# A change to a kernel

A Trainium2 kernel in Tile. Each change is traced through the code before it is run; then its result is given, and at the end why.

## The inputs

From the reference program:

~~~python
D_MODEL = 1024
BATCH = 1
SEQ = 512
DEPTH = 1
EPS = 1e-6
POOL_WINDOWS = (2, 4, 8, 16)
POOL_GROUPS = 4
POOL_WIDTH = D_MODEL // 2
POOL_GROUP_DIM = POOL_WIDTH // POOL_GROUPS
DN_HEADS = 8
DN_HEAD_DIM = 128
DN_WIDTH = DN_HEADS * DN_HEAD_DIM
CONV_WIDTH = 4
CHUNK = 64
PEER_HEADS = 8
N_KEYS = 128
N_EXPERTS = N_KEYS * N_KEYS
PEER_TOPK = 16
PEER_HALF = 128
PEER_QUERY_DIM = 2 * PEER_HALF
PEER_BLOCK = 64
SPLIT_POINTS = (
    POOL_WIDTH,
    POOL_WIDTH + 3 * DN_WIDTH,
    POOL_WIDTH + 4 * DN_WIDTH,
    POOL_WIDTH + 4 * DN_WIDTH + DN_HEADS,
    POOL_WIDTH + 4 * DN_WIDTH + 2 * DN_HEADS,
    POOL_WIDTH + 4 * DN_WIDTH + 2 * DN_HEADS + D_MODEL,
)
IN_COLS = POOL_WIDTH + 4 * DN_WIDTH + 2 * DN_HEADS + 2 * D_MODEL
SSD_HEADS = 16
SSD_HEAD_DIM = 64
SSD_INNER = SSD_HEADS * SSD_HEAD_DIM
SSD_GROUPS = 2
SSD_STATE = 128
SSD_CONV = 4
SSD_SCAN_CHUNK = CHUNK
CONV_DIM = SSD_INNER + 2 * SSD_GROUPS * SSD_STATE
SB_HEADS = 16
SB_HEAD_DIM = 64
SB_BLOCK = 128
def setup_inputs(seed=0):
    out = dict(first_inputs(seed))
    for name, value in second_inputs(seed + 1).items():
        if name != "x":
            out[name + "_2"] = value
    return out
def setup_inputs(seed=0):
    import zlib
    import numpy as np
    out = dict(_drawn_inputs(seed))
    spreads = {}
    factors = {'b_gate_2': 8.0, 'conv_b_2': 3.309}
    for name, (base, spread) in spreads.items():
        noise = np.random.default_rng([zlib.crc32(name.encode()), seed]).standard_normal(out[name].shape)
        drawn = base * np.exp(spread * noise) if base else spread * noise
        out[name] = __import__('jax').numpy.asarray(drawn.astype(out[name].dtype))
    for name, factor in factors.items():
        out[name] = (out[name] * factor).astype(out[name].dtype)
    return out
~~~

## The kernel

This version passes the check below. Parts that the changes do not touch are left out, as marked.

~~~python
from collections import deque
from contextlib import ExitStack
import numpy as np
import concourse.bass as bass
import concourse.tile as tile
from concourse import mybir
F32 = mybir.dt.float32
F32R = mybir.dt.float32r
F16 = mybir.dt.float16
BF = mybir.dt.bfloat16
I32 = mybir.dt.int32
U32 = mybir.dt.uint32
AF = mybir.ActivationFunctionType
OP = mybir.AluOpType
AX = mybir.AxisListType
PSUM = bass.MemoryType.PSUM
DRAM = bass.MemoryType.DRAM
EPS = 1e-6
GS = 2.0 ** 15
S, D = 512, 1024
NT = 4
H1 = 8
TOPK = 16
WINS = (2, 4, 8, 16)
PAIRS = [(a, min(16, 16 // (a + 1))) for a in range(16)]
NCAND = sum(n for _, n in PAIRS)
V_MIX, V_PS, V_CW, V_DNN, V_FFN, V_NPRE = 0, 8, 12, 108, 109, 117
# ... lines 28 to 42 stand in the diff
        self.n += 1
        return f"{s}_{self.n}"
    def dump(self, name, ap):
        if name in self.a:
            self.nc.sync.dma_start(out=self.a[name], in_=ap)
    def spawn(self, gen, delay=0.0, slack=1.5):
# ... lines 49 to 54 stand in the diff
        except StopIteration:
            self.bg.remove(task)
            return False
        task[1] = max(task[1], self.t - task[2]) + d
        return True
    def pump(self):
        if self.nest:
            return
        self.nest = True
        for task in list(self.bg):
            while task[1] <= self.t and self.step(task):
                pass
# ... lines 67 to 72 stand in the diff
                for o in list(self.bg):
                    if o is not task:
                        while o[1] <= self.t and self.step(o):
# ... lines 76 to 82 stand in the diff
            self.pump()
    def mm(self, ps, l, r, **kw):
        n = 1
        for d in r.shape[1:]:
            n *= d
        self.nc.tensor.matmul(ps, l, r, **kw)
        self.t += max(n, 64) * (4 if r.dtype == F32 else 1) / 2400
    def tr(self, ps, src, ident):
        self.nc.tensor.transpose(ps, src, ident)
        self.t += 0.11
    def rsqrt(self, pool, out, v, tag):
        nc = self.nc
        shp = list(v.shape)
# ... lines 96 to 102 left out
    def split(self, src, hi, lo, scale=None):
        nc = self.nc
        if scale is None:
            nc.scalar.copy(hi, src)
            nc.vector.tensor_tensor(lo, src, hi.bitcast(F32), OP.subtract)
        else:
            nc.scalar.activation(hi, src, AF.Copy if isinstance(scale, float) else AF.Identity, scale=scale)
            nc.vector.scalar_tensor_tensor(out=lo, in0=src, scalar=scale, in1=hi.bitcast(F32),
                                           op0=OP.mult, op1=OP.subtract)
    def fetch(self, i):
# ... lines 113 to 117 left out
        if len(src.shape) == 3:
# ... lines 119 to 121 left out
    def part(self, i):
# ... lines 123 to 129 left out
        eng = self.nc.vector if self.l_dve(i) else self.nc.gpsimd
        eng.tensor_tensor(l, raw, h.bitcast(F32), OP.subtract)
        self.parts[i] = (h, l)
        self.fetched[i] = None
        if self.more or any(raw is r for r in self.raw2):
            self.raws.append(raw)
# ... lines 136 to 140 left out
    def slab(self, name, *idx):
        i = self.cur
        self.cur += 1
        self.rec.append((name, idx))
# ... lines 145 to 158 left out
        if len(src.shape) == 3:
            c = src.shape[1]
            return h.rearrange("p (c w) -> p c w", c=c), l.rearrange("p (c w) -> p c w", c=c)
        return h, l
    def mm3(self, ps, terms, mid=None):
# ... lines 164 to 173 left out
    def proj_feat(self, name, idxs, act, consume, bufs=2, mid=None):
# ... lines 175 to 178 left out
        if self.pending:
# ... lines 180 to 182 left out
            pss = [self.pmm.tile([128, 512], F32, name=self.nm("pf"), tag="mm", bufs=bufs) for _ in first]
# ... lines 184 to 234 left out
    def feat(self, src, dh, dl, scale, pool=None):
        def chunk(c):
            ps = (pool or self.pmm).tile([128, 512], F32, name=self.nm("tp"), tag="tp", bufs=2)
# ... lines 238 to 241 left out
    def sumsq_rs(self, src, rs, div, junk):
        nc = self.nc
        ss = self.sm.tile([128, NT], F32, name=self.nm("ss"), tag="ss4", bufs=2)
# ... lines 245 to 257 left out
    def softplus(self, pool, out, x, tag):
        nc = self.nc
        shp = list(x.shape)
        def T():
            return pool.tile(shp, F32, name=self.nm("sp"), tag=tag + str(T.k), bufs=1)
        T.k = 0
# ... lines 264 to 269 left out
        nc.scalar.activation(e, ab, AF.Exp, scale=-1.0)
# ... lines 271 to 280 left out
    def consts(self):
        nc, a = self.nc, self.a
        self.ctx.enter_context(self.tc.manual_schedule())
        cp = self.ctx.enter_context(self.tc.tile_pool(name="consts", bufs=1))
        self.cp = cp
        self.ident = cp.tile([128, 128], F32, name="ident")
# ... lines 287 to 299 left out
        self.ones = cp.tile([128, 128], F32, name="ones")
# ... lines 301 to 314 left out
        self.big = self.ctx.enter_context(self.tc.tile_pool(name="big", bufs=1))
    def block1(self):
        with self.tc.tile_pool(name="block1sm", bufs=1) as self.sm:
            self.block1_()
    def block1_(self):
        nc, a, tc = self.nc, self.a, self.tc
        vec = self.vec
        with ExitStack() as ctx:
            big = self.big
            self.pmm = ctx.enter_context(tc.tile_pool(name="b1ps", bufs=1, space=PSUM))
# ... lines 325 to 351 left out
            self.drain(self.ba)
# ... lines 353 to 374 left out
            self.drain(bg0)
# ... lines 376 to 385 left out
            self.drain(bg1)
# ... lines 387 to 404 left out
            ss = sm.tile([128, NT, 4], F32, name="ssf")
            def put_h(i):
                def f(t, ps):
                    o = h_out[:, t:t + 2, i * 256:i * 256 + 256]
                    nc.vector.tensor_tensor(o, o, ps, OP.add)
                    junk = self.wk.tile([128, 528], F32, name=self.nm("hj"), tag="sg", bufs=4)[:, :256]
                    for k in range(2):
                        nc.scalar.activation(junk, o[:, k, :], AF.Square, accum_out=ss[:, t + k, i:i + 1])
                    if i < 3 or t == 0:
                        return
                    rs = self.rms(ss)
                    for k in range(NT):
                        if k == 2:
                            nc.scalar.activation(hn[:, k, :], h_out[:, k, :], AF.Copy, scale=rs[:, k:k + 1])
                        else:
                            nc.vector.tensor_scalar(hn[:, k, :], h_out[:, k, :], rs[:, k:k + 1], None, op0=OP.mult)
# ... lines 421 to 427 left out
        ps = self.pmm.tile([128, 512], F32, name=self.nm("pn"), tag="sc", bufs=bufs)
# ... lines 429 to 476 left out
    def conv(self, f, ps, base, nf, out_ap, bias=None):
        nc, vec = self.nc, self.vec
        cw = lambda j: vec[:, base + j * nf + f:base + j * nf + f + 1]
        y = self.wk.tile([128, 512], F32, name=self.nm("cy"), tag="cy", bufs=5)
        nc.scalar.activation(y, ps, AF.Identity, scale=cw(3))
# ... lines 482 to 485 left out
        kw = {} if bias is None else dict(bias=bias)
        nc.scalar.activation(out_ap, y if len(out_ap.shape) == 2 else y.rearrange("p (n t) -> p n t", n=NT),
                             AF.Silu, **kw)
    def pool_in(self, xn):
        nc, a, vec = self.nc, self.a, self.vec
        wk = self.wk
# ... lines 492 to 495 left out
        def pool(gi, xa):
# ... lines 497 to 501 left out
            while d < win:
# ... lines 503 to 509 left out
            p = wk.tile([128, 512], F32, name=self.nm("pl"), tag="cy", bufs=5)
# ... lines 511 to 516 left out
            py = self.pmm.tile([128, 512], F32, name=self.nm("py"), tag="tp", bufs=2)
            self.mm(py, pw[:, gi, :], p, start=True, stop=True)
            self.split(py, yh[:, gi, :], yl[:, gi, :], vec[:, V_PS + gi:V_PS + gi + 1])
        def put_x(gi, ps):
# ... lines 521 to 523 left out
            self.pool_last = self.spawn(pool(gi, xa), 0.5)
        self.proj_feat("w_in_t", range(0, 4), xn, put_x)
    def pool_up(self, xn, merged, blocks):
        nc, wk = self.nc, self.wk
        yh, yl = self.yhl
        for i in blocks:
            sg = wk.tile([128, 528], F32, name=self.nm("sga"), tag="sg", bufs=4)[:, :512]
            def put_g(j, ps, sg=sg):
                nc.scalar.activation(sg, ps, AF.Tanh, scale=0.5)
# ... lines 533 to 536 left out
            if self.pool_last in self.bg:
                self.drain(self.pool_last)
            wpl = self.slab("w_pool_t", i // 2)
            for k, sgk in ((i - 1, sg0), (i, sg)):
                ps = self.pmm.tile([128, 512], F32, name=self.nm("pf"), tag="mm", bufs=2)
# ... lines 542 to 547 left out
    def delta_tiles(self, gi):
        big, sm = self.big, self.sm
        HG = 4
        g = {}
        g["qk"] = big.tile([128, HG, NT, 2, 128], F32, name=self.nm("qk"), tag="F")
        ktvs = big.tile([128, 2, NT, HG, 128], F32, name=self.nm("ktvs"), tag="G")
        g["kt"], g["vs"] = ktvs[:, 0], ktvs[:, 1]
        LTAT = big.tile([128, 2, HG, NT, 128], F32, name=self.nm("LTAT"), tag="H")
        g["LT"], g["AT"] = LTAT[:, 0], LTAT[:, 1]
        return g
    def delta_qk(self, gi, g, xn, after=None):
        nc, wk, sm, dn = self.nc, self.wk, self.sm, self.dn
        h0, HG = 4 * gi, 4
        qk, kt = g["qk"], g["kt"]
        sh = [128, NT, HG]
        ss = sm.tile([128, 2, NT, HG], F32, name=self.nm("ssqk"), tag="ssqk", bufs=2)
        sqs = {}
        def finish(hh):
            pss = self.pmm.tile([128, 2, NT], F32, name=self.nm("pss"), tag="tp", bufs=2)
            for j in range(2):
                for n in range(NT):
                    self.mm(pss[:, j, n:n + 1], sqs[hh, j][:, n, :], self.ones[:, 0:1], start=True, stop=True)
            nc.vector.tensor_copy(ss[:, :, :, hh], pss)
            pk = self.pmm.tile([128, NT, 128], F32, name=self.nm("pk"), tag="tp", bufs=2)
            for n in range(NT):
                self.tr(pk[:, n, :], qk[:, hh, n, 0, :], self.ident)
            nc.vector.tensor_copy(kt[:, :, hh, :], pk)
        def late(hh):
            yield 5.5
            finish(hh)
        task = None
        for hh in range(HG):
            def put(j, ps, hh=hh):
                self.conv((8 if j == 0 else 0) + h0 + hh, ps, V_CW, 24, qk[:, hh, :, j, :])
                sqs[hh, j] = wk.tile([128, NT, 128], F32, name=self.nm("sq"), tag="cy", bufs=5)
                nc.scalar.activation(sqs[hh, j], qk[:, hh, :, j, :], AF.Square)
            self.proj_feat("w_in_t", [4 + 2 * (h0 + hh), 5 + 2 * (h0 + hh)], xn, put)
            if after and hh == 0:
                after()
            task = self.spawn(late(hh))
        def norms():
            self.drain(task)
            sse = sm.tile([128, 2, NT, HG], F32, name=self.nm("sse"), tag="sse", bufs=2)
            nc.vector.tensor_scalar(sse, ss, EPS, None, op0=OP.add)
            rr = sm.tile([128, 2, NT, HG], F32, name=self.nm("rr"), tag="rr", bufs=2)
            self.rsqrt(sm, rr, sse, "rtqk")
            nc.vector.tensor_copy(dn["rq"][:, :, h0:h0 + HG], rr[:, 1])
            nk = sm.tile(sh, F32, name=self.nm("nk"), tag="nk", bufs=2)
# ... lines 596 to 602 left out
    def delta_v(self, gi, g, xn):
        nc, wk = self.nc, self.wk
        h0 = 4 * gi
        vs = g["vs"]
        def late(hh, vt):
            yield 6.0
            pv = self.pmm.tile([128, NT, 128], F32, name=self.nm("pv"), tag="tp", bufs=2)
            for n in range(NT):
                self.tr(pv[:, n, :], vt[:, n * 128:(n + 1) * 128], self.ident)
            nc.vector.tensor_tensor(vs[:, :, hh, :], pv, g["nk"][:, :, hh:hh + 1].to_broadcast([128, NT, 128]),
                                    OP.mult)
            g["v"] += 1
        def putv(hh, ps):
            vt = wk.tile([128, 512], F32, name=self.nm("vt"), tag="cy", bufs=5)
            self.conv(16 + h0 + hh, ps, V_CW, 24, vt)
            self.spawn(late(hh, vt))
        self.proj_feat("w_in_t", range(20 + h0, 24 + h0), xn, putv)
    def delta_bg(self, gi, g, zs):
        nc, wk, sm, dn = self.nc, self.wk, self.sm, self.dn
        h0, HG = 4 * gi, 4
        NU = HG * NT
        sh = [128, NT, HG]
        so = sm.tile(sh, F32, name=self.nm("so"), tag="so", bufs=2)
        qk, kt, vs, LT, AT = (g[k] for k in ("qk", "kt", "vs", "LT", "AT"))
        DTs = []
        for hh in range(HG):
            h = h0 + hh
            pd = self.pmm.tile([128, NT, 128], F32, name=self.nm("pd"), tag="sc", bufs=4)
            DT = wk.tile([128, NT, 128], F32, name=self.nm("DT"), tag="DT", bufs=4)
            self.decay(pd, dn["gr"], H1, h, dn["ng"], DT)
            DTs.append(DT)
# ... lines 634 to 637 left out
        for hh in range(HG):
            DT = DTs[hh]
            for n2 in range(2):
                pp = self.pmm.tile([128, 2, 2, 128], F32, name=self.nm("pp"), tag="sc", bufs=4)
                for i in range(2):
                    n = 2 * n2 + i
                    self.mm(pp[:, i], qk[:, hh, n, 0, :], qk[:, hh, n], start=True, stop=True)
# ... lines 645 to 658 left out
        W = wk.tile([4 * NU, 32, 32], F32, name=self.nm("W"), tag="W")
        yield 4.0
        nc.sync.dma_start(out=W, in_=d1)
# ... lines 662 to 666 left out
        for m in range(31):
# ... lines 668 to 670 left out
            nc.vector.tensor_tensor(tmp, V[:, :nj, m:m + 1].to_broadcast(shp),
                                    W[:, m:m + 1, m + 1:].to_broadcast(shp), OP.mult)
# ... lines 673 to 742 left out
        for n in range(NT):
# ... lines 744 to 746 left out
            if n:
                pk = bank("pks")
# ... lines 749 to 766 left out
            nc.vector.tensor_tensor(w, pt, cc[:, n, :, None].to_broadcast([128, HG, 128]), OP.mult)
            if n < NT - 1:
# ... lines 769 to 772 left out
                for hh in range(HG):
                    self.mm(pS[:, hh, :], kt[:, n, hh, :], wd[:, hh, :], start=True, stop=True)
# ... lines 775 to 791 left out
            jk = wk.tile([128, HG, 128], F32, name=self.nm("jk"), tag="cy", bufs=5)
            nc.vector.tensor_tensor(jk, od, od, OP.mult)
            nc.vector.tensor_reduce(out=so[:, n, :], in_=jk, axis=AX.X, op=OP.add)
# ... lines 795 to 803 left out
        for hh in range(HG):
            nc.vector.tensor_tensor(vs[:, :, hh, :], vs[:, :, hh, :],
                                    ro[:, :, hh:hh + 1].to_broadcast([128, NT, 128]), OP.mult)
        while self.zdone < h0 + HG:
            yield 2.0
        yield 5.0
        for hh in range(HG):
            ps = self.pmm.tile([128, 512], F32, name=self.nm("tpo"), tag="sc", bufs=4)
            for t in range(NT):
                self.tr(ps[:, t * 128:(t + 1) * 128], vs[:, t, hh, :], self.ident)
# ... lines 814 to 816 left out
    def peer(self):
        with self.tc.tile_pool(name="peersm", bufs=1) as self.sm:
            self.peer_()
    def peer_(self):
        nc, a, tc, sm, big = self.nc, self.a, self.tc, self.sm, self.big
        h = self.h
        NE = 128
        ND = S - 128
        with ExitStack() as ctx:
            wk = self.wk = ctx.enter_context(tc.tile_pool(name="pwk", bufs=1))
            dr = ctx.enter_context(tc.tile_pool(name="pdr", bufs=1, space=DRAM))
            Gd = dr.tile([ND // 32, 128, 128, 32], F32, name="Gd")
            Ad = dr.tile([NE // 4, 128, 4, ND], F32, name="Ad")
            pmain = ctx.enter_context(tc.tile_pool(name="pps", bufs=1, space=PSUM))
            self.pmm = pmain
            ctx2 = ExitStack()
            self.ptp = ctx2.enter_context(tc.tile_pool(name="pps1", bufs=1, space=PSUM))
            hn = self.hn
            wf = big.tile([128, D], F32, name="wf", tag="A")
            nc.sync.dma_start(out=wf, in_=a["brow"][:, B_FFN:B_FFN + D].to_broadcast([128, D]))
# ... lines 837 to 840 left out
            nc.sync.dma_start(out=self.iota, in_=a["row"][:, R_IOTA:].to_broadcast([128, 128]))
            hnh = big.tile([128, 8, 512], F32R, name="hnh", tag="F")
            hnl = big.tile([128, 8, 512], F32R, name="hnl", tag="G")
            self.pending = self.feat(hn, hnh, hnl, lambda c: self.vec[:, V_FFN + c:V_FFN + c + 1], self.ptp)
            kt = big.tile([128, 2, H1, 128], F32, name="kt", tag="D")
            keys = [kt[:, i] for i in range(2)]
            nc.sync.dma_start(out=keys[0], in_=a["keys1"])
            nc.sync.dma_start(out=keys[1], in_=a["keys2"])
            vi = hn[:, 1:3, :].rearrange("p a (t r f h k) -> p (a t) r f h k", t=2, r=2, f=2, h=H1)
            self.iota8 = sm.tile([128, 128, 8], F16, name="iota8")
            nc.vector.tensor_copy(self.iota8, self.iota[:, :, None].to_broadcast([128, 128, 8]))
            self.rv = vi[:, :, 0]
            self.rix = vi[:, :, 1].bitcast(U32)
            qh = big.tile([128, 4, 2, 512], F32, name="qh", tag="H")
            qs, gather = [], []
            def scores(hh):
                ps = self.ptp.tile([128, 2, NT, 128], F32, name=self.nm("psc"), tag="gb", bufs=2)
                for hf in range(2):
                    for t in range(NT):
                        self.mm(ps[:, hf, t, :], qs[2 * hh + hf][:, t * 128:(t + 1) * 128], keys[hf][:, hh, :],
                                start=True, stop=True)
                return ps
            def selects():
                ready = deque()
                for hh in range(H1):
                    while len(qs) < 2 * hh + 2:
                        yield 0.5
                    if not ready:
                        yield 1.5
                        ready.append(scores(hh))
                        yield 1.5
                    sc = ready.popleft()
                    for t in range(NT):
# ... lines 874 to 880 stand in the diff
                                gather.append(self.spawn(self.gather(hn), slack=30.0))
                        if t == 2 and len(qs) >= 2 * hh + 4:
                            ready.append(scores(hh + 1))
            def put_q(j, ps):
                if j == 0:
                    nc.vector.tensor_tensor(hn[:, 0, :], hn[:, 0, :], wf, OP.mult)
                if j % 2 == 0:
                    k = (j // 2) % 6
                    pair = qh[:, k] if k < 4 else wk.tile([128, 2, 512], F32, name=self.nm("q"), tag="o12", bufs=2)
                    qs.extend((pair[:, 0], pair[:, 1]))
                nc.scalar.copy(qs[j], ps)
            sel = self.spawn(selects())
            self.proj_feat("w_q_t", range(16), (hnh, hnl), put_q)
            def chain():
                while sel in self.bg:
                    yield 1.0
                for t in (1, 2, 3):
                    yield from self.route(t)
                    yield from self.gates(t, Gd)
            routing = self.spawn(chain())
# ... lines 901 to 907 left out
            n0 = 0
            def stage(mid=None):
                nonlocal n0
                st = wk.tile([128, 4, ND], F32, name=self.nm("st"), tag="st", bufs=2)
                for k in range(4):
                    nc.scalar.activation(st[:, k, :], down(n0 + k), AF.Gelu)
                    if mid and k == 1:
                        mid()
                nc.sync.dma_start(out=Ad[n0 // 4], in_=st)
                n0 += 4
            while routing in self.bg:
                stage()
            self.l_dve = lambda i: i % 4 == 0
            self.raws.extend(hn[:, 1 + i, :] for i in range(2))
            ar = big.tile([128, 2, 4, ND], F32, name="ar", tag="D")
            gr = big.tile([128, 2, ND // 32, 4, 32], F32, name="gr", tag="H")
            def load_g(dst, ib):
                nc.sync.dma_start(out=dst, in_=Gd[:, :, 4 * ib:4 * ib + 4, :].rearrange("b j i t -> j b i t"))
            def load_s(ib):
                if 4 * ib < n0:
# ... lines 928 to 939 left out
            def up(i, whl, then=None):
                uh, ul = self.slab("up_t", i)
                wh, wl = whl
                for t in range(3):
                    sl = slice(t * 128, t * 128 + 128)
                    for k, (l, r) in enumerate(((wh, uh), (wh, ul), (wl, uh))):
                        for f in range(2):
                            self.mm(ys[t][:, f, :], l[:, sl], r[:, f * 512:(f + 1) * 512],
                                    start=(self.nup == 0 and k == 0), stop=(self.nup == NE - 1 and k == 2))
# ... lines 949 to 951 left out
                if self.nup == NE - 12:
                    self.more = False
                    self.raws = deque(r for r in self.raws if any(r is b for b in self.raw2))
                if self.nup == NE - 4:
                    assert not any(r is xraw[0] for r in self.fetched.values())
                    self.wf = xraw[0]
                    nc.sync.dma_start(out=self.wf, in_=a["brow"][:, B_FIN:B_FIN + D].to_broadcast([128, D]))
# ... lines 959 to 961 left out
            for ib in range(2):
                if n0 < NE:
# ... lines 964 to 967 left out
            py = ctx.enter_context(tc.tile_pool(name="pps2", bufs=1, space=PSUM))
            ys = [py.tile([128, 2, 512], F32, name=f"y{t}") for t in range(1, NT)]
            gf = {}
            def load_f(ib):
                if n0 <= 4 * ib < NE:
                    gf[ib] = wk.tile([128, ND // 32, 4, 32], F32, name=self.nm("gf"), tag="st", bufs=2)
                    load_g(gf[ib], ib)
            load_f(n0 // 4)
# ... lines 976 to 984 left out
            self.pace = ((NE * 18 * 512 + (NE - n0) * 24 * ND) / 2400 - self.pace2) / (256 - self.ngather)
            pend = [staged()]
            for _ in range(3):
                pend.append(staged())
                up(*pend.pop(0))
            for i in range(n0, NE):
# ... lines 991 to 995 left out
                pend.append((i, weigh(at, gf[i // 4][:, :, i % 4, :])))
                up(*pend.pop(0))
                while si < n0 and si * (NE - n0) < (i - n0 + 1) * n0:
                    pend.append(staged())
                    up(*pend.pop(0))
            while si < n0:
                pend.append(staged())
                if si < n0:
                    up(*pend.pop(0))
            *pend, last = pend
            for p in pend:
                up(*p)
            self.drain(gather[0])
# ... lines 1009 to 1015 left out
            up(*last, add)
# ... lines 1017 to 1029 left out
    def route(self, t, head=None):
        nc, wk = self.nc, self.wk
        W = lambda n, shp, dt=F32, b=1: wk.tile(shp, dt, name=self.nm(n), tag=n, bufs=b)
        hs = slice(0, H1) if head is None else slice(head, head + 1)
        heads, nh = range(hs.start, hs.stop), hs.stop - hs.start
        v, ix = self.rv[:, t, :, hs], self.rix[:, t, :, hs]
        src = W("rsrc", [128, 2, 2, 128]).rearrange("p r f (h k) -> p r f h k", h=H1)[:, :, :, hs]
# ... lines 1037 to 1039 left out
        dst = W("cand", [128, 2, H1, NCAND])[:, :, hs]
        bc = lambda x, n: x.to_broadcast([128, 2, nh, n])
# ... lines 1042 to 1045 left out
            o += nb
        d = dst[..., o:o + 6].rearrange("p r h (a b) -> p r h a b", a=3)
        for b_ in range(2):
            nc.vector.tensor_tensor(d[..., b_], src[:, :, 0, :, 5:8], bc(src[:, :, 1, :, b_:b_ + 1], 3), OP.add)
# ... lines 1050 to 1067 stand in the diff
        for i in range(nh):
            for k in range(16):
                eq = W("eq", [128, NCAND], b=2)
# ... lines 1071 to 1079 stand in the diff
        nc.vector.tensor_tensor(gate, gate, gs[:, :, None].to_broadcast(s8), OP.mult)
# ... lines 1081 to 1087 stand in the diff
        W = lambda n, shp, dt=F32, b=1: wk.tile(shp, dt, name=self.nm(n), tag=n, bufs=b)
        i12 = W("rsrc", [128, 2, 2, 128])[:, 0]
        iu = W("pos", [128, 128], U32)
        nc.vector.tensor_scalar(iu, eid, 7, None, op0=OP.logical_shift_right)
# ... lines 1092 to 1098 stand in the diff
        self.tr(ps[:, 2, :], gate.rearrange("p h k -> p (h k)"), self.ident)
        T = W("T16", [128, 4, 128], F16)
        nc.scalar.copy(T[:, 0:2], ps[:, 0:2])
        nc.scalar.activation(T[:, 2], ps[:, 2], AF.Copy, scale=GS)
        yield 2.0
# ... lines 1104 to 1119 stand in the diff
        last = None
        shp = [128, 128, 8]
        for b in range(4):
            stg = self.big.tile([128, 128, 32], F32, name=self.nm("stg"), tag="DH"[b % 2])
            for s in range(4):
                x = 32 * b + 8 * s
                col = lambda k: T[:, k, None, x:x + 8].to_broadcast(shp)
                oi = W("eq", [128, 512], F32, 2).bitcast(F16).rearrange("p (i t) -> p i t", t=8)
                o0 = W("oh0", [128, 512], F32, 2).bitcast(F16).rearrange("p (i t) -> p i t", t=8)
                o1 = W("o12", [128, 2, 512], F32, 2).bitcast(F16).rearrange("p k (i t) -> p k i t", t=8)
# ... lines 1130 to 1142 stand in the diff
        h = self.h
        ru = self.big.tile([128, 4, D], F32, name="ringu", tag="A")
        rv = self.big.tile([128, 4, D], F32, name="ringv", tag="B")
        act = wk.tile([128, 128], F32, name=self.nm("act"), tag="act")
        wgt = wk.tile([128, 128], F32, name=self.nm("wgt"), tag="wgt")
        items = []
        for hh in range(H1 + 1):
            for k in range(16):
                if hh < H1:
                    items.append((0, 16 * hh + k))
                if hh:
                    items.append((1, 16 * (hh - 1) + k))
        done, nf, self.ngather = [0, 0], 0, 0
        def fetch():
            nonlocal nf
            while (nf < len(items) and items[nf][1] < done[items[nf][0]] + 4
# ... lines 1159 to 1166 left out
        for n, (kind, s) in enumerate(items):
            while nf <= n:
                yield 0.5
                fetch()
            if kind == 0:
                nc.vector.scalar_tensor_tensor(out=hn[:, 3, :], in0=ru[:, s % 4, :], scalar=1.0, in1=hn[:, 0, :],
                                               op0=OP.mult, op1=OP.mult, accum_out=act[:, s:s + 1])
                if s % 16 == 15:
                    sl = slice(s - 15, s + 1)
                    nc.scalar.activation(wgt[:, sl], act[:, sl], AF.Gelu)
                    nc.vector.tensor_tensor(wgt[:, sl], wgt[:, sl], gate[:, s // 16, :], OP.mult)
# ... lines 1178 to 1180 left out
            yield self.pace
            done[kind] = s + 1
            self.ngather += 1
            fetch()
    def widen(self, gw, g, nh):
        nc = self.nc
        nc.vector.memset(gw, 0.0)
        for k in (0, 32):
            nc.vector.tensor_copy(gw[:, :, k:k + nh], g)
    def decay_rows(self, gr, gw, nh, bufs):
        nc = self.nc
        ps = self.pmm.tile([128, 512], F32, name=self.nm("pgr"), tag="sc", bufs=bufs)
        for n in range(NT):
            self.mm(ps[0:32 + nh, n * 128:n * 128 + 128], gw[:, n, :], self.triu, start=True, stop=True)
        nc.scalar.copy(gr[0:32 + nh], ps[0:32 + nh])
        nc.vector.tensor_tensor(gr[32:32 + nh], ps[32:32 + nh], gr[32:32 + nh].bitcast(F32), OP.subtract)
    def decay(self, pd, gr, nh, col, nb, out):
        nc = self.nc
        self.mm(pd, self.identb, self.mnegb[:, None, :].to_broadcast([128, NT, 128]),
                start=True, stop=False, skip_group_check=True)
        self.mm(pd, self.pick[0:32 + nh, col:col + 1].to_broadcast([32 + nh, 128]),
                gr[0:32 + nh].rearrange("p (n i) -> p n i", n=NT), start=False, stop=True, skip_group_check=True)
        for n in range(NT):
            nc.scalar.activation(out[:, n, :], pd[:, n, :], AF.Exp, bias=nb[:, n, col:col + 1])
    def block2(self):
        with self.tc.tile_pool(name="block2sm", bufs=1) as self.sm:
            self.block2_()
    def block2_(self):
# ... lines 1209 to 1212 left out
        with ExitStack() as ctx:
            wk = self.wk = ctx.enter_context(tc.tile_pool(name="swk", bufs=1))
            self.pmm = ctx.enter_context(tc.tile_pool(name="sps", bufs=1, space=PSUM))
# ... lines 1216 to 1222 left out
            late = None
            def turn(src, dst, copy):
                yield 4.5
                pt = self.pmm.tile([128, NT, 128], F32, name=self.nm("ptb"), tag="tp", bufs=2)
                for n in range(NT):
                    self.tr(pt[:, n, :], src[:, n * 128:(n + 1) * 128], self.ident)
# ... lines 1229 to 1237 left out
            def put_xs(f, ps):
# ... lines 1239 to 1241 left out
                late = self.spawn(turn(y, xt[:, :, f * 128:(f + 1) * 128], nc.vector.tensor_copy))
# ... lines 1243 to 1257 left out
            self.drain(norm)
# ... lines 1259 to 1266 left out
        with ExitStack() as ctx:
            wk = self.wk = ctx.enter_context(tc.tile_pool(name="bwk", bufs=1))
            self.pmm = ctx.enter_context(tc.tile_pool(name="bps", bufs=1, space=PSUM))
# ... lines 1270 to 1280 left out
            def qk_slab(f, which, mid):
                def put(j, ps):
                    scale = (0.125, 1.0)[which]
                    T = lambda n, b=1: wk.tile([128, 512], F32R, name=self.nm(n), tag=f"{n}{which}", bufs=b)
# ... lines 1285 to 1349 left out
        with ExitStack() as ctx:
            wk = self.wk = ctx.enter_context(tc.tile_pool(name="cwk", bufs=1))
            self.pmm = ctx.enter_context(tc.tile_pool(name="cps", bufs=1, space=PSUM))
# ... lines 1353 to 1356 left out
            ss = sm.tile([128, NT, 4], F32, name="ss3")
            x2 = self.x2
            def put_o(i):
                def f(t, ps):
                    sl = slice(i * 256, i * 256 + 256)
                    for k in range(2):
                        nc.scalar.activation(junk, ps[:, k, :], AF.Square, accum_out=ss[:, t + k, i:i + 1])
                    nc.vector.tensor_tensor(out[:, t:t + 2, sl], ps,
                                            wpost[:, None, sl].to_broadcast([128, 2, 256]), OP.mult)
                    if i < 3 or t == 0:
                        return
                    rs = self.rms(ss)
                    for k in range(NT):
                        if k == 3:
                            nc.scalar.activation(out[:, k, :], out[:, k, :], AF.Copy, scale=rs[:, k:k + 1])
                            nc.gpsimd.tensor_tensor(out[:, k, :], out[:, k, :], x2[:, k, :], OP.add)
                        else:
                            nc.vector.scalar_tensor_tensor(out=out[:, k, :], in0=out[:, k, :], scalar=rs[:, k:k + 1],
                                                           in1=x2[:, k, :], op0=OP.mult, op1=OP.add)
                        nc.sync.dma_start(out=a["out"][k * 128:(k + 1) * 128, :], in_=out[:, k, :])
# ... lines 1377 to 1384 left out
    def norms2(self, xnh, xnl, xs):
        nc, sm, h = self.nc, self.sm, self.h
        hw, ss = self.hw, self.ss2
        T = lambda n: sm.tile([128, NT], F32, name=n)
# ... lines 1389 to 1399 left out
        def finish():
            yield 12.0
            self.rsqrt(sm, r1, v1, "rt4")
            for t in range(NT):
                nc.vector.tensor_scalar(h[:, t, :], hw[:, t, :], r1[:, t:t + 1], None, op0=OP.mult)
                yield 2.0
# ... lines 1406 to 1408 left out
    def scan_rates(self, xn):
        nc, a, sm, wk = self.nc, self.a, self.sm, self.wk
# ... lines 1411 to 1413 left out
        T = lambda n, dt=F32: sm.tile(sh, dt, name=n)
# ... lines 1415 to 1443 left out
    def scan(self, xt, yt, late):
        while late in self.bg:
            yield 1.0
        nc, wk, r, bc, bt = self.nc, self.wk, self.sr, self.bc, self.bt
# ... lines 1448 to 1507 left out
        ready = None
        weights(0)
        yield 2.0
        for h in range(16):
# ... lines 1512 to 1515 left out
            ready = h, within(h)
            yield 3.0
        apply(*ready)
    def scan_norm(self, task, yt, zt, yf, B8):
        nc, sm = self.nc, self.sm
        while task in self.bg:
            yield 1.0
        s8 = sm.tile([128, NT, 2], F32, name="s8g")
        for t in range(NT):
            nc.vector.tensor_tensor(yt[:, t, :], yt[:, t, :], zt[:, t, :], OP.mult)
            for g in range(2):
                nc.scalar.activation(zt[:, t, g * 512:(g + 1) * 512], yt[:, t, g * 512:(g + 1) * 512], AF.Square,
                                     accum_out=s8[:, t, g:g + 1])
# ... lines 1529 to 1542 left out
    def gate2(self, xn, slab, col, mid=None, fn=AF.Tanh):
        sg = self.wk.tile([128, 512], F32, name=self.nm("sg2"), tag="sg", bufs=4)
        self.proj_feat("w_in2_t", [slab], xn, lambda j, ps: self.nc.scalar.activation(
            sg, ps, fn, scale=0.5, bias=self.hbg[:, col:col + 1]), mid=mid)
        return sg
    def stick(self, s_, vt, og, oh, ol):
        nc, wk = self.nc, self.wk
# ... lines 1550 to 1552 left out
        W = lambda n, dt=F32: wk.tile([128, 1280], dt, name=self.nm(n), tag=n, bufs=1)
        for f in range(8):
# ... lines 1555 to 1572 left out
            hi, lo = W("sbh", F32R), W("sbl", F32R)
# ... lines 1574 to 1681 left out
    for name, shape in outs.items():
# ... lines 1683 to 1696 left out
~~~

## The check

Each version is built for the chip and then run in the instruction-level simulator with its race detector on. The run must end, and the outputs must be finite and agree with the reference within bounds. A version can fail by a data race, a semaphore race, a deadlock, NaN or inf, wrong values, a read of memory that it has not written, or a refusal by the build. The simulator fills memory that was never written with NaN and refuses most reads of bytes that still belong to an earlier tile. Tile gives a tile its slot at its first write; tiles of one tag take their slots in the order in which the code first writes them, while other ready work may be reordered; a deadlock over slots is found when the kernel is built.

## Change 1, to the kernel above

~~~diff
--- before.py
+++ after.py
@@ -28,15 +28,39 @@
 V_CW2, V_CB2, V_BG2, V_SSDN, V_N = 125, 173, 185, 201, 209
 R_AL, R_DTB, R_AL2, R_DTB2, R_DSK, R_INV, R_IOTA, R_N = 0, 8, 16, 32, 48, 64, 128, 256
 B_FFN, B_FIN, B_POST = 0, 1024, 2048
+class Engine:
+    def __init__(self, k, i, eng, per_elem):
+        self.k, self.i, self.eng, self.per_elem = k, i, eng, per_elem
+    def __getattr__(self, name):
+        f = getattr(self.eng, name)
+        if name == "dma_start" or not callable(f):
+            return f
+        def call(*args, **kw):
+            n = 0
+            for ap in (*args, *kw.values()):
+                if hasattr(ap, "shape"):
+                    n = max(n, int(np.prod(ap.shape[1:])) / (2 if ap.dtype == F16 else 1))
+            done = self.k.done
+            done[self.i] = max(done[self.i], self.k.t) + 0.06 + n * self.per_elem
+            return f(*args, **kw)
+        return call
+class Core:
+    def __init__(self, k, nc):
+        self.nc = nc
+        self.vector, self.scalar = Engine(k, 0, nc.vector, 0.00106), Engine(k, 1, nc.scalar, 0.0009)
+    def __getattr__(self, name):
+        return getattr(self.nc, name)
 class K:
     def __init__(self, tc, ctx, a, plan=None):
-        self.tc, self.nc, self.ctx, self.a = tc, tc.nc, ctx, a
+        self.tc, self.ctx, self.a = tc, ctx, a
+        self.done, self.forced = [0.0, 0.0], False
+        self.nc = Core(self, tc.nc)
         self.n = 0
         self.plan, self.rec = plan, []
         self.fetched, self.parts, self.cur = {}, {}, 0
         self.t, self.bg, self.nest = 0.0, [], False
         self.pending = None
-        self.pace, self.pace2, self.gpace = 4.5, 1.0, 5.0
+        self.pace, self.pace2, self.gpace = 4.5, 1.0, 4.5
         self.rpace, self.space, self.routed = 3.4, 2.2, 0
         self.l_dve = lambda i: False
     def nm(self, s):
@@ -49,6 +73,13 @@
         task = [gen, self.t + delay, slack]
         self.bg.append(task)
         return task
+    def when(self, t):
+        while self.t < t and not self.forced:
+            yield t - self.t
+    def dve(self, lat=0.2):
+        return self.when(self.done[0] + lat)
+    def act(self, lat=0.2):
+        return self.when(self.done[1] + lat)
     def step(self, task):
         try:
             d = next(task[0])
@@ -67,6 +98,7 @@
         self.nest = False
     def drain(self, task):
         nested, self.nest = self.nest, True
+        forced, self.forced = self.forced, self.forced or nested
         while task in self.bg:
             if task[1] > self.t and not nested:
                 self.t = task[1]
@@ -76,7 +108,7 @@
                             pass
             if task in self.bg:
                 self.step(task)
-        self.nest = nested
+        self.nest, self.forced = nested, forced
     def until(self, cond):
         while not cond():
             self.t = max(self.t, min(o[1] for o in self.bg))
@@ -874,7 +906,7 @@
                         self.top16(*((sc[:, hf, t, :],
                                       wk.tile([128, 128], F32, name=self.nm("sc2"), tag="sc2", bufs=2),
                                       self.rv[:, t, hf, hh, :], self.rix[:, t, hf, hh, :]) for hf in range(2)))
-                        yield self.space
+                        yield from self.dve(-1.0)
                         if t == 0:
                             yield from self.route(0, hh)
                             if hh == 0:
@@ -1050,18 +1082,19 @@
         o += 6
         nc.vector.tensor_tensor(dst[..., o:o + 8], src[:, :, 0, :, 8:16], bc(src[:, :, 1, :, 0:1], 8), OP.add)
         cand, cidx = dst[:, 0], dst[:, 1]
-        yield 2.0 if nh > 1 else 0.5
+        yield from self.dve(-1.0)
         tv = W("tv", [128, H1, 16])[:, hs]
         pos = W("pos", [128, H1, 16], U32)[:, hs]
         ct = W("ct", [128, 2, NCAND])
         for i in range(0, nh, 2):
             self.top16(*((cand[:, j, :], ct[:, j % 2, :], tv[:, j, :], pos[:, j, :]) for j in range(i, min(i + 2, nh))))
-            yield self.space if nh > 1 else 0.7
+            yield from self.dve(-1.0)
         if t or not head:
             self.eidg = [W(f"eid{t == 0}", [128, 128], U32), W(f"gate{t == 0}", [128, H1, 16])]
         eid, gate = self.eidg[0], self.eidg[1][:, hs]
         s8 = [128, nh, 16]
         nc.vector.tensor_tensor(gate, tv, tv[:, :, 0:1].to_broadcast(s8), OP.subtract)
+        ready = self.done[0] + 0.3
         pf = W("pf", [128, H1, 16])[:, hs]
         nc.vector.tensor_copy(pf, pos)
         ef = W("ef", [128, H1, 16])[:, hs]
@@ -1071,9 +1104,10 @@
                 nc.vector.scalar_tensor_tensor(out=eq, in0=self.iota[:, 0:NCAND], scalar=pf[:, i, k:k + 1],
                                                in1=cidx[:, i, :], op0=OP.is_equal, op1=OP.mult,
                                                accum_out=ef[:, i, k:k + 1])
-            if i == 0:
-                nc.scalar.activation(gate, gate, AF.Exp)
-            yield self.rpace
+                if i == 0 and k == 11:
+                    yield from self.when(ready)
+                    nc.scalar.activation(gate, gate, AF.Exp)
+            yield from self.dve(-1.0)
         gs = W("gs", [128, H1])[:, hs]
         nc.vector.tensor_reduce(out=gs, in_=gate, axis=AX.X, op=OP.add)
         nc.vector.reciprocal(gs, gs)
@@ -1081,7 +1115,7 @@
         nc.vector.tensor_copy(eid[:, 16 * hs.start:16 * hs.stop], ef.rearrange("p h k -> p (h k)"))
         if t == 0:
             self.eid0, self.routed = self.eidg, head + 1
-        yield 2.0 if nh > 1 else 0.5
+        yield from self.dve(-1.0)
     def gates(self, t, Gd):
         nc, wk = self.nc, self.wk
         eid, gate = self.eidg
@@ -1092,7 +1126,7 @@
         nc.vector.tensor_copy(i12[:, 0], iu)
         nc.vector.tensor_scalar(iu, eid, 127, None, op0=OP.bitwise_and)
         nc.vector.tensor_copy(i12[:, 1], iu)
-        yield 1.5
+        yield from self.dve()
         ps = self.ptp.tile([128, 4, 128], F32, name=self.nm("pt3"), tag="tp", bufs=2)
         self.tr(ps[:, 0, :], i12[:, 0], self.ident)
         self.tr(ps[:, 1, :], i12[:, 1], self.ident)
@@ -1104,16 +1138,11 @@
         nc.vector.scalar_tensor_tensor(out=T[:, 3], in0=ps[:, 2], scalar=GS, in1=T[:, 2],
                                        op0=OP.mult, op1=OP.subtract)
         def finish(b, s, stg, o0, o1):
-            for q4 in range(2):
-                ps = self.ptp.tile([128, 4, 2, 128], F32, name=self.nm("pg4"), tag="gb", bufs=2)
-                for q in range(4):
-                    x = 4 * q4 + q
-                    self.mm(ps[:, q], o0[:, :, x], o1[:, :, :, x], start=True, stop=True)
-                c = 8 * s + 4 * q4
-                hi = W("oh3", [128, 512], b=2).rearrange("p (q i) -> p q i", q=4)
-                nc.scalar.activation(hi, ps[:, :, 0], AF.Copy, scale=1 / GS)
-                nc.vector.scalar_tensor_tensor(out=stg[:, :, c:c + 4].rearrange("p i t -> p t i"), in0=ps[:, :, 1],
-                                               scalar=1 / GS, in1=hi, op0=OP.mult, op1=OP.add)
+            ps = self.ptp.tile([128, 8, 128], F32, name=self.nm("pg8"), tag="gb", bufs=2)
+            for q in range(8):
+                for k in range(2):
+                    self.mm(ps[:, q], o0[:, :, q], o1[:, k, :, q], start=(k == 0), stop=(k == 1))
+            nc.scalar.activation(stg[:, :, 8 * s:8 * s + 8].rearrange("p i t -> p t i"), ps, AF.Copy, scale=1 / GS)
             if s == 3:
                 for i in range(0, 128, 32):
                     nc.sync.dma_start(out=Gd[4 * (t - 1) + b][:, i:i + 32], in_=stg[:, i:i + 32])
@@ -1130,13 +1159,16 @@
                 nc.vector.tensor_tensor(oi, self.iota8, col(0), OP.is_equal)
                 nc.vector.tensor_tensor(o1[:, 0], oi, col(2), OP.mult)
                 nc.vector.tensor_tensor(o1[:, 1], oi, col(3), OP.mult)
+                nc.vector.tensor_tensor(o0, self.iota8, col(1), OP.is_equal)
+                made = self.done[0] + 0.2
                 yield self.gpace / 2
                 if last:
-                    finish(*last)
-                nc.vector.tensor_tensor(o0, self.iota8, col(1), OP.is_equal)
-                last = (b, s, stg, o0, o1)
+                    yield from self.when(last[0])
+                    finish(*last[1:])
+                last = (made, b, s, stg, o0, o1)
                 yield self.gpace / 2
-        finish(*last)
+        yield from self.when(last[0])
+        finish(*last[1:])
     def gather(self, hn):
         nc, a, wk = self.nc, self.a, self.wk
         eid, gate = self.eid0
~~~

### Trace

**Step 1. Inventory.**
- `Engine`/`Core` wrap `nc.vector` and `nc.scalar` and keep a modelled finish time in `self.done`.
- `K.__init__` builds `self.nc = Core(self, tc.nc)` and lowers `gpace` from 5.0 to 4.5.
- `when`, `dve` and `act` are new; `drain` saves and sets `forced`.
- `selects` and `route` replace fixed yields by `self.dve(-1.0)`. The Exp on `gate` moves inside the `k` loop, at `k == 11`.
- `gates` replaces a yield with `self.dve()`. `finish` uses one `pg8` tile of tag "gb" with accumulating matmuls and one ScalarE copy into `stg`; tag "oh3" is gone from it. `o0` is written before `finish(*last[1:])`, and `last` gains `made`.

**Step 2. The wrapper.** `Engine.__init__` sets `k, i, eng, per_elem` as instance attributes, so `__getattr__` is reached only for other names and does not recurse. `Core` stores `nc` first, and `nc.tensor`, `nc.sync` and `nc.gpsimd` fall through. The call returns `f(*args, **kw)` with operands untouched. For `scalar_tensor_tensor` on `hn[:, 3, :]`, n = 1024, so `done[0]` grows by 0.06 + 1.085. Floats, enums and `None` have no `shape`, and anything with a `shape` here is an access pattern with a `dtype`. `self.t` is set later in `__init__` than `Core`, but it is read only inside a call, after construction. `nc.vector.tensor_copy` passed to `turn` is the wrapped closure and is called the same way. The wrapper changes no emitted instruction.

**Step 3. Can `when` loop for ever while the kernel is built?** It runs `while self.t < t and not self.forced: yield t - self.t`. `step` sets `task[1] = max(task[1], self.t - task[2]) + d` with d > 0. Take t = 100, target 102, task[1] = 99: the next value is 101, above `self.t`, so the pump leaves the task. At t = 101.2, d = 0.8 and task[1] = 101.8; at 101.9, 101.9 again or slightly later; after 102 it leaves. A lagging task with a small d repeats lag/d times, which is finite and short except for a near coincidence of floats. In an outer `drain`, `self.t = task[1]` moves the clock itself. In a nested drain the clock stands still, but `forced` becomes true through `self.forced or nested`, so `when` ends at once. The old value is restored on exit. Progress holds.

**Step 4. Does zero-yield running break anything in `selects`?** If `done[0] - 1.0` is already past, `yield from` yields nothing and the generator goes on, but each `top16` pushes `done[0]` ahead, so it soon stops. The data hazard is `qs`: pair hh = 6 reuses `qh[:, 0]` and hh = 7 reuses `qh[:, 1]`, by `k = (j // 2) % 6`. Thus `scores(0)` and `scores(1)` must be written in the code before those copies. One projection column block costs about 24 × 512 / 2400 = 5.1 model units, so pair 6 arrives near 65 to 72 units after the start. `scores(0)` waits for two entries of `qs` (near 10) plus 1.5. `scores(1)` comes at `t == 2` of hh = 0: three selections and one small `route`, ten to fifteen units of VectorE work. Only a backlog of about 45 units in `done[0]` on entry would reverse the order. The projection's low parts go to `gpsimd`, as `self.l_dve = lambda i: False` starts out, and that engine is not counted. What earlier phases leave in `done[0]` stands partly in omitted lines, but nothing printed builds such a backlog.

**Step 5. PSUM "gb" in `selects`.** `scores(hh + 1)` is made at `t == 2` while `sc` of hh is still read at t = 3: two live tiles, `bufs=2`. The next is made at t == 2 of hh + 1, when hh has no reader left to write. Nothing waits on a later instruction.

**Step 6. `route` and the moved Exp.** `gate` is written by the subtract; `ready = self.done[0] + 0.3`; Exp is written at i = 0, k = 11; the reduce into `gs` follows all i. For head mode, nh = 1, i = 0 exists and k reaches 11, so Exp is written exactly once. For nh = 8 it is also once, over all heads. Tile orders subtract, Exp and reduce by their accesses. The new yield inside the k loop lets `gather` run; its tags are "act", "wgt", "A" and "B", so "eq" is not taken from under the loop, whose result is `ef` anyway. `gather` reads `gate[:, s // 16, :]` of `self.eid0`; `self.routed` is still set after the final `eid` and `gate` writes. Local `ready` is distinct from the deque in `selects`.

**Step 7. `finish`.** `pg8` is [128, 8, 128] F32: 4096 bytes, two banks, as large as the old [128, 4, 2, 128]. Each `ps[:, q]` is 512 bytes: q = 0..3 in one bank, 4..7 in the next. For q = 0, k = 0 starts and k = 1 stops; then q = 1 starts. The Trainium skill's PSUM page says a first matmul clears the written bits of the whole bank but not the data. Since q = 0 has already received both terms, clearing its bits at q = 1 loses nothing. The last, q = 7, is the same. Groups never interleave, because k is the inner loop.
Operands: `o0[:, :, q]` is [128, 128] F16 and `o1[:, k, :, q]` is [128, 128] F16, with output 128 × 128 fp32. `o1[:, 0]` carries the high part and `o1[:, 1]` the residual, both scaled by `GS`, so PSUM holds hi + lo, and `scale=1 / GS` gives the former hi/GS + lo/GS. The output view is `p t i`, [128, 8, 128], matching `ps`. Columns 8s..8s+7 are filled: s = 0 gives 0..7, s = 3 gives 24..31, so all 32 are written before the DMA of `stg`. ScalarE may read PSUM and write SBUF.

**Step 8. Rotation with `o0` moved.** Trip 0 writes oi, o1, o0 in slot 0. Trip 1 writes slot 1 and then `finish` of trip 0 reads slot 0. Trip 2 takes slot 0, whose readers were written in trip 1. Trip 15 takes slot 1, and the closing `finish(*last[1:])` reads it. "eq", "oh0" and "o12" all have two buffers. `last[1:]` is (b, s, stg, o0, o1), which matches the signature. The q pairs of hh = 4, 5 share "o12", but `chain` waits until `sel` is gone, after their scores.
`stg` for b = 2 takes tag D after b = 0's DMAs, written at its s = 3. `kt` and `qh` have had their last readers by then too.

**Step 9. Does the changed pace break the counts around `stage`?** `while routing in self.bg: stage()` adds 4 to `n0` each time, about 4 × 24 × 384 / 2400 = 15.4 units. The limit is 32 stages, 490 units. Three token tiles' worth of `route` plus `gates` is about 3 × (16 × 4.5 + 30), near 300 units, which alone brings `n0` near 80. `made` is 0.2 after four F16 operations of about 0.6 each, which fits inside 4.5. Whether the slab plan is recorded with the same `n0` stands in omitted lines; the printed wrapper is deterministic.

**Step 10. Weighing.** No certain fault was found. Possible ones are the order of `scores(1)` against pair 7 under a large backlog, and a plan mismatch in unseen code. The riskiest new access is the paired accumulation in `pg8`, closed by `start=(k == 0), stop=(k == 1)` with k innermost. The forecast is that the version passes.

Verdict before the run: it passes the check (chance of passing: 84 in 100).

### Result

The version read memory that it had not written, or went out of bounds.

~~~text
RuntimeError: Attempt to read data for sbuf tensor qh_4309 (id: 384) accessed memory that's potentially conflicting with
  - mh_3513 (line 359, 
~~~

## Trying a fix

The message, cut after "(line 359, ", refuses a read of `qh_4309` bytes that still belong to the earlier tile `mh_3513`; line 359 stands with `mh_3513`. So a half of `qh` is read before its copy. At even j, `qs.extend((pair[:, 0], pair[:, 1]))` publishes both halves, but `nc.scalar.copy(qs[j], ps)` fills only the first; the other waits for the next `put_q`, likely one block (about 5.1 units) later. Both length tests in `selects` pass in that gap, and `scores` reads both halves. Fixed yields held selection behind the gap; `yield from self.dve(-1.0)`, in `selects` and in `route`, lets the `t == 2` test fall into it. The repair must make a length count written halves. Doing it in `put_q` mends both tests and keeps the new pacing.

~~~diff
--- before.py
+++ after.py
@@ -885,5 +885,5 @@
             self.rix = vi[:, :, 1].bitcast(U32)
             qh = big.tile([128, 4, 2, 512], F32, name="qh", tag="H")
-            qs, gather = [], []
+            qs, qpairs, gather = [], [], []
             def scores(hh):
                 ps = self.ptp.tile([128, 2, NT, 128], F32, name=self.nm("psc"), tag="gb", bufs=2)
@@ -920,6 +920,8 @@
                     k = (j // 2) % 6
                     pair = qh[:, k] if k < 4 else wk.tile([128, 2, 512], F32, name=self.nm("q"), tag="o12", bufs=2)
-                    qs.extend((pair[:, 0], pair[:, 1]))
-                nc.scalar.copy(qs[j], ps)
+                    qpairs.append(pair)
+                half = qpairs[-1][:, j % 2]
+                nc.scalar.copy(half, ps)
+                qs.append(half)
             sel = self.spawn(selects())
             self.proj_feat("w_q_t", range(16), (hnh, hnl), put_q)
~~~

Each entry of `qs` now appears only after its copy, so both tests admit `scores` only when both halves are written. No tile, slot or operand changes. A test that now fails at `t == 2` sends the head through the waiting path, still with at most two "gb" tiles. The later scores shift the schedule slightly, which could move the number of stages or expose a second timing fault in left-out lines; that risk is moderate. Chance of passing: 82 in 100.

The patched version passed the check.

The pass confirms that `scores` read a half of `qh` that no earlier traced instruction had written; the patched version was not run on a chip. It cures that: each half enters `qs` after its copy. No part of the change is given up, only the early reads. "lets the `t == 2` test fall into it" is not shown: the waiting path may have met the gap. The two tests in `selects` could be mended instead.

## Why change 1 failed

Tile takes dependencies from traced order, so a read traced before its write does not wait for that write; the refusal is the simulator's. Before the change the printed lines show only pace for the later heads: 4 × 2.2 + (0.5 + 0.7 + 3.4 + 0.5) = 13.9 units per head. `scores(0)` precedes these yields, so left-out lines must cover it. On a chip the matmul would use old bytes: harm.

The trace in hindsight. Step 4 went wrong. It names the right list and asks only about later overwriting: "`scores(0)` waits for two entries of `qs` (near 10) plus 1.5". It took an entry in `qs` for a written half, though two entries stand after one copy. Its own 5.1 units per block is longer than the 1.5 wait, and its remark that the zero-yield run "soon stops" does not place `scores(hh + 1)` outside the gap. Step 5 then checked that call only for PSUM slots.

Step 10 repeated the omission by ranking the order of `scores(1)` against pair 7 as the risk there. That reuse of `qh[:, 1]` also stands in the passing kernel and in the patched version, with no explicit guard in the printed lines.

To carry over. When a change replaces fixed yields in a generator by computed ones, check every condition that lets it read a buffer: an entry listed before its copy does not show that the buffer was written, and the old delay may have been the only protection.
